# A change to a kernel

A Trainium2 kernel in raw Bass. Each change is traced through the code before it is run; then its result is given, and at the end why.

## The inputs

From the reference program:

~~~python
D_MODEL = 1024
BATCH = 1
SEQ = 512
DEPTH = 2
GRID_W = 64
CTX_LEN = 256
N_MIXERS = 2
N_FNET_LAYERS = (DEPTH + 1) // 2
N_RWKV_LAYERS = DEPTH // 2
N_VRES_LAYERS = N_RWKV_LAYERS - 1
FNET_GROUPS = 4
FNET_GROUP_DIM = D_MODEL // FNET_GROUPS
HEAD_SIZE = 64
N_HEADS = D_MODEL // HEAD_SIZE
D_DECAY_LORA = 64
D_AAA_LORA = 64
D_MV_LORA = 32
D_GATE_LORA = 128
N_DIRS = 2
N_EXPERTS = 16
D_EXPERT = 1024
CAPACITY_FACTOR = 2
NORM_EPS = 1e-6
LNX_EPS = 64e-5
CHUNK = 128
D_MIX = D_MODEL
GMLP_HEADS = 4
GMLP_HEAD_DIM = 64
GMLP_W = GMLP_HEADS * GMLP_HEAD_DIM
SSD_HEADS = 6
SSD_HEAD_DIM = 64
SSD_W = SSD_HEADS * SSD_HEAD_DIM
SSD_GROUPS = 2
SSD_STATE = 64
SSD_CONV = 4
SSD_XBC = SSD_W + 2 * SSD_GROUPS * SSD_STATE
MLA_HEADS = 6
MLA_NOPE = 64
MLA_ROPE = 32
MLA_V = 64
MLA_W = MLA_HEADS * MLA_V
MLA_Q_RANK = 384
MLA_KV_RANK = 256
ROPE_BASE = 10000.0
D_FF = 4 * D_MODEL
EPS = 1e-6
IN_WIDTHS = (2 * GMLP_W, SSD_W, SSD_XBC, SSD_HEADS, MLA_Q_RANK, MLA_KV_RANK, MLA_ROPE)
def setup_inputs(seed=0):
    out = dict(first_inputs(seed))
    for name, value in second_inputs(seed + 1).items():
        if name != "x":
            out[name + "_2"] = value
    return out
def setup_inputs(seed=0):
    import zlib
    import numpy as np
    out = dict(_drawn_inputs(seed))
    spreads = {}
    factors = {'ada_b': 3.055,
     'fnet_bo': 8.0,
     'rw_w1': 3.51,
     'rw_w2': 3.481,
     'rw_lnx_b': 8.0,
     'gmlp_v_norm_g_2': 8.0,
     'gmlp_b_s_2': 8.0,
     'ssd_conv_b_2': 2.832,
     'ssd_norm_g_2': 4.084,
     'mla_q_norm_g_2': 8.0,
     'mla_kv_norm_g_2': 8.0,
     'final_norm_g_2': 2.816}
    for name, (base, spread) in spreads.items():
        noise = np.random.default_rng([zlib.crc32(name.encode()), seed]).standard_normal(out[name].shape)
        drawn = base * np.exp(spread * noise) if base else spread * noise
        out[name] = __import__('jax').numpy.asarray(drawn.astype(out[name].dtype))
    for name, factor in factors.items():
        out[name] = (out[name] * factor).astype(out[name].dtype)
    return out
~~~

## The kernel

This version passes the check below. Parts that the changes do not touch are left out, as marked.

~~~python
import math
from contextlib import ExitStack
import numpy as np
import concourse.bass as bass
from concourse import mybir
F32 = mybir.dt.float32
F32R = mybir.dt.float32r
ALU = mybir.AluOpType
ACT = mybir.ActivationFunctionType
AX = mybir.AxisListType.X
P = 128
D = 1024
KT = D // P
TX, TC = 512, 256
TA = TX + TC
# ... lines 16 to 29 left out
    off, at = 0, {}
# ... lines 31 to 35 left out
        at[name] = off
# ... lines 37 to 39 left out
def weight_plan(a):
    plan = []
    def cols(name, src, width=256):
        n = src.shape[1]
        for i, c in enumerate(range(0, n, width)):
            plan.append((f"{name}.{i}", src[:, c:min(n, c + width)]))
    def ada(i):
        cols(f"ada{i}", a["ada_w"][i])
    def moe(i):
        plan.append((f"router{i}", a["moe_router"][i]))
        def part(nm, e):
            for r in range(2):
                for n in range(2):
                    plan.append((f"w{nm}{i}.{e}.{r}.{n}",
# ... lines 54 to 61 left out
    plan.append(("dftC", a["dftC"]))
    plan.append(("dftTc", a["dftTc"]))
    plan.append(("dftT.0", a["dftT"][:, 0:TX]))
    plan.append(("dftT.1", a["dftT"][:, TX:2 * TX]))
    cols("fwo", a["fnet_wo"][0])
    moe(0)
    ada(1)
    plan.append(("w1", a["w1cat"]))
    plan.append(("w2", a["w2cat"]))
    plan.append(("a1", a["a1cat"]))
    plan.append(("a2", a["a2cat"]))
    cols("wk", a["rw_wk"][0])
    cols("wv", a["rw_wv"][0])
    cols("wr", a["rw_wr"][0])
    plan.append(("g1", a["rw_g1"][0]))
    plan.append(("g2", a["rw_g2"][0]))
    for n in range(5):
        plan.append((f"hold.{n}", None))
    cols("wo", a["rw_wo"][0])
    moe(1)
    for l in range(2):
        w = a["w_in_2"][l]
# ... lines 84 to 95 stand in the diff
        for half in range(2):
            for i in range(8 * half, 8 * half + 8):
                plan.append((f"i{l}.m1.{i}", a["mlp_w1_2"][l, :, 256 * i:256 * i + 256]))
            for n in range(2):
                for r in range(4 * half, 4 * half + 4):
                    plan.append((f"i{l}.m2.{n}.{r}",
                                 a["mlp_w2_2"][l, 512 * r:512 * r + 512, 512 * n:512 * n + 512]))
    return plan
def build(nc, a, out, table):
    marks = {}
    ctx = ExitStack()
    with ctx:
        def sb(name, shape):
            return ctx.enter_context(nc.sbuf_tensor(name, shape, F32))
        def semaphore(name):
# ... lines 111 to 116 left out
        H, H_r = both("H", [P, KT, TA])
# ... lines 118 to 129 left out
        SCRW = 22900
        scr, scr_r = both("scr", [P, SCRW])
        ps = ctx.enter_context(nc.psum_tensor("ps", [P, 8, 512], F32))
        dram = {s: nc.dram_tensor(f"st_{s}", (P, KT, TA), F32).ap() for s in STREAMS}
        def S(off, *dims, of=scr):
            n = int(np.prod(dims))
            assert off + n <= SCRW, (off, dims)
            t = of[:, off:off + n]
            if len(dims) == 2:
                return t.rearrange("p (a b) -> p a b", b=dims[1])
            if len(dims) == 3:
                return t.rearrange("p (a b c) -> p a b c", b=dims[1], c=dims[2])
            if len(dims) == 4:
                return t.rearrange("p (a b c d) -> p a b c d", b=dims[1], c=dims[2], d=dims[3])
            return t
        sems = {
            "T": semaphore("tensor_done"), "V": semaphore("vector_done"),
            "A": semaphore("scalar_done"), "G": semaphore("pool_done"),
            "const": semaphore("constants_loaded"), "out": semaphore("output_stored"),
        }
        for i in range(NSLOT):
            sems[f"slot{i}"] = semaphore(f"weight_slot_{i}_loaded")
        for i in range(5):
            sems[f"st{i}"] = semaphore(f"stage_tile_{i}_stored_by_pool")
            sems[f"sa{i}"] = semaphore(f"stage_tile_{i}_stored_by_scalar")
        for i in range(2):
            sems[f"ld{i}"] = semaphore(f"chunk_buffer_{i}_loaded")
        sems["aux"] = semaphore("stage_constants_loaded")
        tensor_done, vector_done, scalar_done, pool_done = (sems[e] for e in "TVAG")
        inputs_in, constants_in, output_out = sems["const"], sems["aux"], sems["out"]
        count = dict.fromkeys(sems, 0)
        waited = {}
        def did(e, ins, name=None, by=1):
            count[e] += by
            if name is not None:
                assert name not in marks, name
                marks[name] = (e, count[e])
        def at(step):
            e, v = table.get(step, ("T", 1)) if not table else table[step]
            return sems[e], v
        def later(eng, step):
            e, v = table.get(step, ("T", 1)) if not table else table[step]
            fresh = waited.get((eng.engine, e), 0) < v
            if fresh:
                waited[eng.engine, e] = v
            return fresh
        def own(eng, e):
            waited[eng.engine, e] = count[e]
            return sems[e], count[e]
# ... lines 179 to 186 left out
        def bank(pe, key):
            b = nbank[0] % 8
            nbank[0] += 1
            if owner[b] is not None:
                if later(pe, "free." + owner[b]):
                    pe.wait_ge(*at("free." + owner[b]))
            owner[b] = key
            marks["bank." + key] = ("bank", b)
            return ps[:, b, :]
        def tile(eng, key):
            if later(eng, key):
                eng.wait_ge(*at(key))
            return ps[:, table["bank." + key][1] if table else 0, :]
        plan = weight_plan(a)
        place = {name: (i % NSLOT, src.shape if src is not None else None) for i, (name, src) in enumerate(plan)}
        def weight(pe, name, of=ring):
            if later(pe, "w." + name):
                pe.wait_ge(*at("w." + name))
            s, (rows, cols) = place[name]
            n = max(1, rows // P)
            return of[0:min(P, rows), s, 0:n * cols].rearrange("p (k c) -> p k c", c=cols)
        block = ctx.enter_context(nc.Block())
        @block.sync
        def _(sp):
            def load(dst, src, name):
                did("const", sp.dma_start(dst, src).then_inc(inputs_in, 16), by=16)
# ... lines 213 to 220 left out
            for i, (name, src) in enumerate(plan):
# ... lines 222 to 225 left out
                if i >= NSLOT:
                    if later(sp, "wf." + plan[i - NSLOT][0]):
                        sp.wait_ge(*at("wf." + plan[i - NSLOT][0]))
                rows, cols = src.shape
                n = max(1, rows // P)
                dst = ring[0:min(P, rows), i % NSLOT, 0:n * cols].rearrange("p (k c) -> p k c", c=cols)
                did(f"slot{i % NSLOT}", sp.dma_start(dst, src.rearrange("(k p) c -> p k c", p=min(P, rows))).then_inc(sems[f"slot{i % NSLOT}"], 16), "w." + name, by=16)
            if later(sp, "final"):
                sp.wait_ge(*at("final"))
            did("out", sp.dma_start(out.rearrange("(k p) t -> p k t", p=P), H[:, :, 0:TX]).then_inc(output_out, 16), by=16)
            sp.wait_ge(sems["out"], 16)
        V, A_, T_, G_ = "V", "A", "T", "G"
# ... lines 238 to 241 left out
        def residual_scalar(act, tag, segs, norm, tiles=range(KT)):
            w = sum(s[1] for s in segs)
            for m in tiles if norm in EARLY else ():
                if later(act, f"{tag}.x{m}"):
                    act.wait_ge(*at(f"{tag}.x{m}"))
                did(A_, act.activation(H[:, m, 0:w], X[:, m, 0:w], ACT.Square).then_inc(scalar_done, 1), f"{norm}.sq{m}")
        def norm_sum(dve, norm, k, w):
# ... lines 249 to 252 left out
            did(V, dve.tensor_tensor(H[:, 0, 0:w], H[:, 0, 0:w], H[:, k, 0:w], ALU.add).then_inc(vector_done, 1))
# ... lines 254 to 256 left out
        def norm_scalar(act, tag, segs, n, shift):
            w = sum(s[1] for s in segs)
            rs = small_rs
            for k in range(KT) if tag not in EARLY else ():
                did(A_, act.activation(H[:, k, 0:w], X[:, k, 0:w], ACT.Square).then_inc(scalar_done, 1), f"{tag}.sq{k}")
            for s0, sn in segs:
                t = tile(act, f"{tag}.ss{s0}")
                did(A_, act.activation(rs[:, s0:s0 + sn], t[:, 0:sn], ACT.Sqrt, bias=eps[:, 0:1], scale=1.0 / D).then_inc(scalar_done, 1), f"free.{tag}.ss{s0}")
# ... lines 265 to 272 left out
        def norm_tensor(pe, tag, segs):
            if later(pe, f"{tag}.sum"):
                pe.wait_ge(*at(f"{tag}.sum"))
            for s0, sn in segs:
                b = bank(pe, f"{tag}.ss{s0}")
                did(T_, pe.matmul(b[:, 0:sn], ones[:, :], H[:, 0, s0:s0 + sn], start=True, stop=True).then_inc(tensor_done, 1), f"{tag}.ss{s0}")
# ... lines 279 to 324 left out
        def ada_vector(dve, i):
# ... lines 326 to 335 left out
            for n in range(2):
                sc = ada[:, 24 * n + 8:24 * n + 16, :]
                g = vec[:, VEC["norm_g"] + 16 * i + 8 * n:VEC["norm_g"] + 16 * i + 8 * n + 8]
                did(V, dve.scalar_tensor_tensor(gsc[:, n, :, :], sc, 1.0,
                                                g.unsqueeze(2).to_broadcast([P, KT, 2]), ALU.add, ALU.mult).then_inc(vector_done, 1), f"gsc{i}.{n}")
            dve.wait_ge(*own(dve, V))
        def part(dve, i, n):
            t = tile(dve, f"ada{i}.{n}")
            o = VEC["ada_b"] + 48 * i + 12 * n
            did(V, dve.tensor_tensor(ada[:, 12 * n:12 * n + 12, :], t[:, 0:24].rearrange("p (m c) -> p m c", c=2),
                                     vec[:, o:o + 12].unsqueeze(2).to_broadcast([P, 12, 2]), ALU.add).then_inc(vector_done, 1), f"free.ada{i}.{n}")
# ... lines 347 to 404 left out
        def fnet_scalar(act):
            for tt in range(6):
                for g in range(1, 4, 2):
                    t = tile(act, f"f1.{tt}.{g}")
                    did(A_, act.activation(Z[:, tt, g, :], t, ACT.Copy).then_inc(scalar_done, 1), f"free.f1.{tt}.{g}")
        def fnet_vector(dve):
# ... lines 411 to 414 left out
            for s0, sn in (SEGS[1], SEGS[0]):
                for d in range(KT):
                    t = tile(dve, f"f2.{d}.{s0}")
                    did(V, dve.tensor_copy(H[:, d, s0:s0 + sn], t[:, 0:sn]).then_inc(vector_done, 1), f"free.f2.{d}.{s0}")
# ... lines 419 to 421 left out
            for k in range(KT):
                for i, (s0, sn) in enumerate(SEGS):
                    did(V, dve.tensor_scalar(X[:, k, s0:s0 + sn], X[:, k, s0:s0 + sn], fb[:, k, i:i + 1], None, ALU.add).then_inc(vector_done, 1))
# ... lines 425 to 1043 left out
        def rows(q):
            return slice(64 * q, 64 * q + 64)
# ... lines 1046 to 1078 left out
        def wkv_scalar(act):
# ... lines 1080 to 1090 left out
            did("sa0", act.dma_start(MD[:, :, :], a["md"].rearrange("p (d c) -> p d c", d=2)).then_inc(sems["sa0"], 16), by=16)
            did("sa0", act.dma_start(LM[:, :, :], a["lm"].rearrange("p (d c) -> p d c", d=2)).then_inc(sems["sa0"], 16), "wkvc", by=16)
            for u, d, c, img, first in steps[0]:
                for n, s in chunk_streams(d, False):
                    did(f"sa{1 + d}", act.dma_start(LD[:, d, n, :].rearrange("p (k t) -> p k t", t=CH),
                                                dram[s][:, :, c * CH:c * CH + CH]).then_inc(sems[f"sa{1 + d}"], 16), by=16)
# ... lines 1097 to 1099 left out
            for n, pair in enumerate(steps):
                for u, d, c, img, first in pair:
                    for q in range(2):
                        t = tile(act, f"T{u}.{q}")
                        did(A_, act.activation(odd(BKT[d], q), t.rearrange("p (h c) -> p h c", c=CH), ACT.Copy).then_inc(scalar_done, 1), f"free.T{u}.{q}")
                for l in range(1, LEVELS):
                    for u, d, c, img, first in pair:
                        for g in range(2):
                            t = tile(act, f"G{u}.{l}.{g}")
                            did(A_, act.activation(GT[d][:, 4 * g:4 * g + 4, :], pairs(t), ACT.Copy).then_inc(scalar_done, 1), f"free.G{u}.{l}.{g}")
                    if n + 1 < len(steps) and l >= 4:
                        exps(*steps[n + 1][l - 4])
                for u, d, c, img, first in pair:
                    for g in range(2):
                        t = tile(act, f"Q{u}.{g}")
                        did(A_, act.activation(QB[d][:, 4 * g:4 * g + 4, :], pairs(t), ACT.Copy).then_inc(scalar_done, 1), f"free.Q{u}.{g}")
                for u, d, c, img, first in pair:
                    for g in range(2):
                        t = pairs(tile(act, f"S{u}.{g}"))
                        for q in range(2):
                            did(A_, act.activation(odd(SV[d][rows(1 - q), 8 * g:8 * g + 8, :], q), t[rows(1 - q)], ACT.Copy).then_inc(scalar_done, 1))
                        marks[f"free.S{u}.{g}"] = (A_, count[A_])
        def wkv_vector(dve):
# ... lines 1123 to 1131 left out
            def scan(u, d, c, img, first):
# ... lines 1133 to 1136 left out
                did(V, dve.tensor_tensor_scan(cs, RST, lw, 0.0, ALU.mult, ALU.add).then_inc(vector_done, 1))
                dve.wait_ge(*own(dve, V))
                did(V, dve.tensor_tensor(EM, CS, ld[:, 4, :], ALU.subtract).then_inc(vector_done, 1), f"cs{u}")
            def tildes(u, d, c, img, first):
# ... lines 1141 to 1150 left out
                for q in range(2):
                    did(V, dve.tensor_tensor(b[rows(q), :, 1 - q, :], v3(ld[rows(q), 3, :]), v3(EN[rows(q)]), ALU.mult).then_inc(vector_done, 1))
                    did(V, dve.tensor_tensor(b[rows(q), :, q, :], v3(ld[rows(q), 0, :]), v3(EN[rows(q)]), ALU.mult).then_inc(vector_done, 1))
# ... lines 1154 to 1160 left out
            for n, pair in enumerate(steps):
# ... lines 1162 to 1169 left out
                for u, d, c, img, first in pair:
                    if later(dve, f"nm{u}.0"):
                        dve.wait_ge(*at(f"nm{u}.0"))
                    did(V, dve.tensor_tensor(XI[d][:, :, :], NM[d][0], idb, ALU.add).then_inc(vector_done, 1), f"xi{u}.0.0")
# ... lines 1174 to 1177 left out
                for u, d, c, img, first in pair:
                    for g in range(2):
                        t = tile(dve, f"V{u}.{g}")[0:64, :].rearrange("p (j q c) -> p j q c", q=2, c=CH)
                        for q in range(2):
                            did(V, dve.tensor_copy(odd(SV[d][rows(q), 8 * g:8 * g + 8, :], q), t[:, :, q, :]).then_inc(vector_done, 1))
                        marks[f"free.V{u}.{g}"] = (V, count[V])
                for l in range(1, LEVELS):
                    for u, d, c, img, first in pair:
                        for g in range(2):
                            t = pairs(tile(dve, f"P{u}.{l}.{g}"))
                            x = XI[d][:, 4 * g:4 * g + 4, :]
                            did(V, dve.tensor_tensor(x, t, x, ALU.add).then_inc(vector_done, 1), f"xi{u}.{l}.{g}")
# ... lines 1190 to 1207 left out
                for u, d, c, img, first in pair:
                    for g in range(2):
                        t = pairs(tile(dve, f"Z{u}.{g}"))
                        z = ZS[d][:, 4 * g:4 * g + 4, :]
                        did(V, dve.tensor_tensor(z, t, z, ALU.add).then_inc(vector_done, 1), f"free.Z{u}.{g}")
# ... lines 1213 to 1323 left out
        def post_pool(pool):
            for m in range(KT):
# ... lines 1326 to 1332 left out
                did(G_, pool.tensor_tensor(YC, YC, BV, ALU.add).then_inc(pool_done, 1))
                pool.wait_ge(*own(pool, G_))
                did(G_, pool.tensor_tensor(YA[:, m, :], YC, PL[m % 4][:, 4, :], ALU.mult).then_inc(pool_done, 1), f"yo.{m}")
        def post_vector(dve):
            def centre(m):
# ... lines 1338 to 1342 left out
                did(V, dve.scalar_tensor_tensor(YC, t, -1.0 / 64, YA[:, m, :], ALU.mult, ALU.add).then_inc(vector_done, 1), f"free.mu.{m}")
                t = tile(dve, f"bo.{m}")
                did(V, dve.tensor_tensor(BV, t, PL[m % 4][:, 3, :], ALU.mult).then_inc(vector_done, 1), f"free.bo.{m}")
            def bonus(m):
# ... lines 1347 to 1352 left out
                did(V, dve.tensor_tensor(pl[:, 1, :], pl[:, 1, :], pl[:, 2, :], ALU.add).then_inc(vector_done, 1))
# ... lines 1354 to 1371 left out
        def post_scalar(act):
            def loads(m):
                for n, s in enumerate(("r", "kd0", "kd1", "v", "g")):
                    did(f"sa{m % 4}", act.dma_start(PL[m % 4][:, n, :], dram[s][:, m, 0:TX]).then_inc(sems[f"sa{m % 4}"], 16), by=16)
# ... lines 1376 to 1423 left out
        CQ = S(4096, 3, TX)
        CKV = S(5632, 2, TX)
        QT = S(6656, 6, TX)
        KTT = S(9728, 6, TX)
        VT = S(12800, 4, 384)
        PB = S(14336, 2, 512)
        PTT = S(15360, 2, 512)
        TR = S(16384, 2, 512)
# ... lines 1432 to 1444 stand in the diff
            hk = f"n2{l}"
            for m in range(3):
                w = weight(pe, f"{t0}cq.{m // 2}")
                b = bank(pe, f"{t0}cq{m}")
                for k in range(KT):
                    if later(pe, f"{hk}.h{k}"):
                        pe.wait_ge(*at(f"{hk}.h{k}"))
                    ins = pe.matmul(b, w[:, k, (m % 2) * P:(m % 2) * P + P], H[:, k, 0:TX], start=k == 0, stop=k == KT - 1)
                did(T_, ins.then_inc(tensor_done, 1), f"{t0}cq{m}")
                if m:
                    marks[f"wf.{t0}cq.{m // 2}"] = (T_, count[T_])
            marks[f"wf.{t0}cq.0"] = marks[f"wf.{t0}cq.0"] if f"wf.{t0}cq.0" in marks else (T_, count[T_])
            w = weight(pe, f"{t0}ckv")
            for m in range(2):
                b = bank(pe, f"{t0}ckv{m}")
                for k in range(KT):
                    ins = pe.matmul(b, w[:, k, m * P:m * P + P], H[:, k, 0:TX], start=k == 0, stop=k == KT - 1)
# ... lines 1462 to 1472 stand in the diff
                for m in range(n):
                    if later(pe, f"{t0}q{nm}{m}"):
# ... lines 1475 to 1509 stand in the diff
                h, i = ORDER[n]
                if later(pe, f"{t0}qt{h}"):
                    pe.wait_ge(*at(f"{t0}qt{h}"))
                if later(pe, f"{t0}kt{h}"):
                    pe.wait_ge(*at(f"{t0}kt{h}"))
# ... lines 1515 to 1518 left out
                pe.matmul(b[:, 0:w], QT[0:96, h, i * P:i * P + P], KTT[0:96, h, 0:w], start=True, stop=False)
# ... lines 1520 to 1528 left out
            def value(n):
# ... lines 1530 to 1535 left out
                for j in range(i + 1):
                    ins = pe.matmul(b[rows(h % 2), 0:P], VT[:, j, 64 * h:64 * h + 64], PTT[:, n % 2, j * P:j * P + P],
# ... lines 1538 to 1547 left out
        def mla_scalar(act, l):
            t0 = f"i{l}."
            for nm, n, o in (("cq", 3, CQ), ("ckv", 2, CKV)):
                for m in range(n):
                    t = tile(act, f"{t0}{nm}{m}")
                    did(A_, act.activation(o[:, m, :], t, ACT.Copy).then_inc(scalar_done, 1), f"{t0}c{nm}{m}")
                    did(A_, act.activation(TQ[:, m + (3 if nm == "ckv" else 0), :], t, ACT.Square).then_inc(scalar_done, 1), f"{t0}q{nm}{m}")
                    marks[f"free.{t0}{nm}{m}"] = (A_, count[A_])
            for nm, n, c in (("cq", 384, 0), ("ckv", 256, 1)):
# ... lines 1557 to 1564 stand in the diff
            def soft(n):
                h, i = ORDER[n]
                w = (i + 1) * P
                t = tile(act, f"{t0}sc{n}")
                if later(act, f"{t0}mx{n}"):
# ... lines 1570 to 1575 left out
            def turned(n):
# ... lines 1577 to 1582 left out
                did(A_, act.activation(PTT[:, n % 2, 0:w], t[:, 0:w], ACT.Copy).then_inc(scalar_done, 1), f"free.{t0}pt{n}")
            N = len(ORDER)
            for n in range(N + 1):
                if n < N:
                    soft(n)
                if n >= 1:
                    turned(n - 1)
        def mla_vector(dve, l):
# ... lines 1591 to 1599 stand in the diff
            did(V, dve.tensor_copy(KTT[HR, :, :], KW[HR, :].unsqueeze(1).to_broadcast([32, 6, TX])).then_inc(vector_done, 1))
            for nm, n, c, o, g in (("cq", 3, 0, CQ, "qg"), ("ckv", 2, 1, CKV, "kvg")):
                if later(dve, f"free.{t0}s{nm}"):
                    dve.wait_ge(*at(f"free.{t0}s{nm}"))
                did(V, dve.reciprocal(RC[:, c, :], RC[:, c, :]).then_inc(vector_done, 1))
                dve.wait_ge(*own(dve, V))
                for m in range(n):
                    if later(dve, f"{t0}c{nm}{m}"):
                        dve.wait_ge(*at(f"{t0}c{nm}{m}"))
                    did(V, dve.scalar_tensor_tensor(o[:, m, :], o[:, m, :], col(g, n * l + m), RC[:, c, :],
                                                    ALU.mult, ALU.mult).then_inc(vector_done, 1))
# ... lines 1611 to 1626 stand in the diff
                w = (i + 1) * P
                t = tile(dve, f"{t0}sc{n}")
                did(V, dve.tensor_reduce(AST[:, 0, n:n + 1], t[:, 0:w], AX, ALU.max).then_inc(vector_done, 1))
                dve.wait_ge(*own(dve, V))
                did(V, dve.tensor_scalar(AST[:, 1, n:n + 1], AST[:, 0, n:n + 1], -SCALE, None, ALU.mult).then_inc(vector_done, 1), f"{t0}mx{n}")
# ... lines 1632 to 1639 left out
            def outv(n):
                h, i = ORDER[n]
                t = tile(dve, f"{t0}o{n}")
                did(V, dve.tensor_copy(MIX[rows(h % 2), 5 + h // 2, i * P:i * P + P], t[rows(h % 2), 0:P]).then_inc(vector_done, 1), f"free.{t0}o{n}")
# ... lines 1644 to 1658 left out
        def gmlp_pool(pool, l):
            did("aux", pool.dma_start(WST, a["wsT"][l].rearrange("h s t -> s h t")).then_inc(constants_in, 16), by=16)
            did("aux", pool.dma_start(GBC, a["vng"][l]).then_inc(constants_in, 16), by=16)
            did("aux", pool.dma_start(GB, a["gbs"][l].rearrange("p (m t) -> p m t", t=P)).then_inc(constants_in, 16), by=16)
            did("aux", pool.dma_start(CAUS, a["caus"]).then_inc(constants_in, 16), f"gmc{l}", by=16)
# ... lines 1664 to 1702 left out
        def gmlp_vector(dve, l):
# ... lines 1704 to 1722 left out
            for m in range(2):
                t = tile(dve, f"{t0}gm{m}").rearrange("p (c t) -> p c t", t=P)
                mm = MIX[:, m, :].rearrange("p (c t) -> p c t", t=P)
                did(V, dve.tensor_tensor(mm, t, GB[:, m, :].unsqueeze(1).to_broadcast([P, 4, P]), ALU.add).then_inc(vector_done, 1), f"free.{t0}gm{m}")
# ... lines 1727 to 1741 left out
        DTW = [scr[0:6, 5632 + 512 * n:6144 + 512 * n] for n in range(5)]
        SEL6 = scr[0:6, 8192 - 2560:8192 - 2560 + 768]
# ... lines 1744 to 1746 left out
        SM6 = small[0:6, 64:68]
        CAU2 = S(21792, P)
        SE = S(5632 + 2560 - 1024, 2, 512)
        def ssd_pool(pool, l):
# ... lines 1751 to 1756 stand in the diff
            did("aux", pool.dma_start(H[0:6, 1, 0:512], a["rst128"]).then_inc(constants_in, 16), f"ssd2{l}", by=16)
        HF = H[:, :, :].rearrange("p k t -> p (k t)")
        DT = [HF[0:6, 2 * TA + 512 * n:2 * TA + 512 * n + 512] for n in range(5)]
        SELH = HF[0:6, 0:768].rearrange("p (h c) -> p h c", c=P)
        RS6 = HF[0:6, TA:TA + 512]
# ... lines 1762 to 1773 stand in the diff
                    b = bank(pe, f"{t0}{nm}{m}")
                    for k in range(KT):
                        ins = pe.matmul(b, w[:, k, (m % 2) * P:(m % 2) * P + P], H[:, k, 0:TX], start=k == 0, stop=k == KT - 1)
                    did(T_, ins.then_inc(tensor_done, 1), f"{t0}{nm}{m}")
                    if m % 2 or m == n - 1:
                        marks[f"wf.{t0}{nm}.{m // 2}"] = (T_, count[T_])
# ... lines 1780 to 1802 left out
            for g in range(2):
                b = bank(pe, f"{t0}cb{g}")
                for c in range(4):
                    ins = pe.matmul(b[:, c * P:c * P + P], XBC[rows(g), 3, c * P:c * P + P], XBC[rows(g), 4, c * P:c * P + P],
# ... lines 1807 to 1844 left out
        def ssd_scalar(act, l):
# ... lines 1846 to 1853 left out
            did(A_, act.activation(small[0:6, 70:71], SM6[:, 2 + l:3 + l], ACT.Exp).then_inc(scalar_done, 1), f"{t0}ln")
# ... lines 1855 to 1861 left out
            for h in range(6):
                t = tile(act, f"{t0}ab{h}")
                did(A_, act.activation(ABS[:, h, :], t, ACT.Copy).then_inc(scalar_done, 1), f"free.{t0}ab{h}")
            for c in range(4):
                t = tile(act, f"{t0}tok{c}")
                did(A_, act.activation(TOK[:, c, :], t, ACT.Copy).then_inc(scalar_done, 1), f"free.{t0}tok{c}")
# ... lines 1868 to 1882 left out
        def DTB(l):
            return [scr[0:6, 17408 + 512 * n:17920 + 512 * n] for n in range(2)]
        def ssd_vector(dve, l):
            t0 = f"i{l}."
# ... lines 1887 to 1894 stand in the diff
                t = tile(dve, f"{t0}xbc{m}")
                did(V, dve.tensor_copy(RAW[:, m, :], t).then_inc(vector_done, 1), f"free.{t0}xbc{m}")
                dve.wait_ge(*own(dve, V))
                cw = [col("convw", 20 * l + 5 * j + m) for j in range(4)]
                did(V, dve.tensor_scalar(XBC[:, m, :], RAW[:, m, :], cw[3], col("convb", 5 * l + m), ALU.mult, ALU.add).then_inc(vector_done, 1))
                for j in (2, 1, 0):
                    s = 3 - j
                    dve.wait_ge(*own(dve, V))
                    did(V, dve.scalar_tensor_tensor(XBC[:, m, s:TX], RAW[:, m, 0:TX - s], cw[j], XBC[:, m, s:TX],
                                                    ALU.mult, ALU.add).then_inc(vector_done, 1))
                marks[f"{t0}cv{m}"] = (V, count[V])
            if later(dve, f"{t0}ln"):
                dve.wait_ge(*at(f"{t0}ln"))
# ... lines 1908 to 1911 left out
            did(V, dve.scalar_tensor_tensor(DT[3], y0, 0.0, y1, ALU.max, ALU.add).then_inc(vector_done, 1))
# ... lines 1913 to 1915 left out
            did(V, dve.tensor_tensor_scan(DT[4], RS6, DT[0], 0.0, ALU.mult, ALU.add).then_inc(vector_done, 1), f"{t0}ac")
# ... lines 1917 to 1957 left out
            for c in range(4):
# ... lines 1959 to 1962 left out
                for g in range(2):
                    dd = DEC[rows(g), 1, 6 * c + 3 * g:6 * c + 3 * g + 3].unsqueeze(2).to_broadcast([64, 3, 64])
                    did(V, dve.tensor_tensor(STT_[rows(g), :].rearrange("p (h c) -> p h c", c=64),
                                             HS[rows(g), c, :].rearrange("p (h c) -> p h c", c=64), dd, ALU.mult).then_inc(vector_done, 1))
                dve.wait_ge(*own(dve, V))
                did(V, dve.tensor_tensor(HS[:, c + 1, :], t[:, 0:192], STT_, ALU.add).then_inc(vector_done, 1), f"free.{t0}st{c}")
                dve.wait_ge(*own(dve, V))
            marks[f"{t0}hs"] = (V, count[V])
            for m in range(3):
# ... lines 1972 to 1974 left out
                for q in range(2):
                    if later(dve, f"{t0}ea{2 * m + q}"):
                        dve.wait_ge(*at(f"{t0}ea{2 * m + q}"))
                    did(V, dve.tensor_tensor(MIX[rows(q), 2 + m, :], to[rows(q), :], ABS[rows(q), 2 * m + q, :], ALU.mult).then_inc(vector_done, 1))
                marks[f"free.{t0}yo{m}"] = (V, count[V])
                dve.wait_ge(*own(dve, V))
                did(V, dve.tensor_tensor(y, ta, y, ALU.add).then_inc(vector_done, 1), f"free.{t0}ya{m}")
                dve.wait_ge(*own(dve, V))
                did(V, dve.scalar_tensor_tensor(y, XBC[:, m, :], col("ssdd", 3 * l + m), y, ALU.mult, ALU.add).then_inc(vector_done, 1))
# ... lines 1984 to 2059 left out
        def mlp_scalar(act, l):
            t0 = f"i{l}."
            slots = mlp_slots(l)
            def high_weights(j):
# ... lines 2064 to 2066 left out
                if j >= 2:
                    if later(act, "wf." + slots[j - 2][4]):
                        act.wait_ge(*at("wf." + slots[j - 2][4]))
                did(A_, act.activation(WHI[j % 2], ring[:, place[name][0], :], ACT.Copy).then_inc(scalar_done, 1), f"wh.{name}")
            high_weights(0)
            for k in range(KT):
                did(A_, act.activation(HHI[:, k, :], H[:, k, 0:TX], ACT.Copy).then_inc(scalar_done, 1), f"{t0}hh{k}")
            high_weights(1)
            for j, (half, kind, i, n, name) in enumerate(slots):
                if kind == 1:
# ... lines 2077 to 2082 left out
                    for f in (16 * half + 2 * i, 16 * half + 2 * i + 1):
                        if later(act, f"{t0}rl{f}"):
                            act.wait_ge(*at(f"{t0}rl{f}"))
                        if half and f == 16:
                            if later(act, f"wf.{slots[15][4]}"):
                                act.wait_ge(*at(f"wf.{slots[15][4]}"))
                        did(A_, act.activation(HBH[:, f % 16, :], RL[:, f % 2, :], ACT.Copy).then_inc(scalar_done, 1), f"{t0}hbh{f}")
# ... lines 2090 to 2093 left out
        def mlp_vector(dve, l):
# ... lines 2095 to 2103 left out
            for k in range(KT):
                if later(dve, f"{t0}hh{k}"):
                    dve.wait_ge(*at(f"{t0}hh{k}"))
                did(V, dve.tensor_tensor(H_r[:, k, 0:TX], H[:, k, 0:TX], HHI[:, k, :].bitcast(F32), ALU.subtract).then_inc(vector_done, 1), f"{t0}hl{k}")
# ... lines 2108 to 2170 left out
        def _(dve):
# ... lines 2172 to 2178 left out
            did(V, dve.tensor_scalar(small[:, 32:40], vec[:, VEC["ka"]:VEC["ka"] + 8], -1.0, 1.0, ALU.mult, ALU.add).then_inc(vector_done, 1))
            for st in stages():
# ... lines 2181 to 2186 left out
                elif st == "fg":
                    norm_vector(dve, st, XSEG, vgain("final_g", 0), False)
                    dve.wait_ge(*own(dve, V))
                    for k in range(KT):
                        did(V, dve.tensor_copy(X[:, k, 0:TX], H[:, k, 0:TX]).then_inc(vector_done, 1))
# ... lines 2192 to 2195 left out
                elif st == "end":
                    if STOP is None:
                        norm_vector(dve, st, XSEG, vgain("fin2", 0), False)
                    else:
# ... lines 2200 to 2204 left out
                        did(V, dve.tensor_copy(H[:, :, 0:TX], X[:, :, 0:TX]).then_inc(vector_done, 1))
# ... lines 2206 to 2293 left out
def constants():
# ... lines 2295 to 2315 left out
    for d in range(2):
        strict, incl = (s < t, s <= t) if d == 0 else (s > t, s >= t)
        md.append(np.tile(np.concatenate([strict, incl], 1), (2, 1)))
        for l in range(LEVELS):
            lo, hi = (s >> l, t >> l) if d == 0 else (t >> l, s >> l)
            lm.append(np.tile((lo % 2 == 0) & (hi == lo + 1), (2, 1)))
    c["md"] = np.concatenate(md, 1)
    c["lm"] = np.concatenate(lm, 1)
# ... lines 2324 to 2328 left out
    c["sel6"] = c["sel6"].reshape(6, -1)
    inv = np.power(np.float32(10000.0), -np.arange(16, dtype=f) / np.float32(16))
    ang = np.arange(TX, dtype=f)[None] * inv[:, None].astype(f)
    co, si = np.cos(ang.astype(np.float64)), np.sin(ang.astype(np.float64))
    c["rope"] = np.concatenate([np.concatenate([co, co], 0), np.concatenate([-si, si], 0)], 1)
# ... lines 2334 to 2336 left out
def layout(x):
    c = constants()
    n = {k: np.asarray(v) for k, v in x.items()}
    parts = {
        "norm_g": feature_cols(n["norm_g"].reshape(4, D)), "fnet_bo": feature_cols(n["fnet_bo"]),
        "mix": feature_cols(n["rw_mix"][0]), "w0": feature_cols(n["rw_w0"][0]), "a0": feature_cols(n["rw_a0"][0]),
        "kk": feature_cols(n["rw_kk"]), "ka": feature_cols(n["rw_ka"]), "rk": feature_cols(n["rw_rk"].reshape(1, D)),
# ... lines 2344 to 2346 left out
        "convw": feature_cols(n["ssd_conv_w_2"].reshape(8, 640)), "convb": feature_cols(n["ssd_conv_b_2"]),
        "ssdg": feature_cols(n["ssd_norm_g_2"]), "qg": feature_cols(n["mla_q_norm_g_2"]),
        "kvg": feature_cols(n["mla_kv_norm_g_2"]), "ssdd": feature_cols(np.repeat(n["ssd_d_2"], 64, axis=1)),
        "c": np.stack([feature_cols(n["c"]), feature_cols(n["c_ctx"][None])], 2).reshape(P, 16), "iop": c.pop("iop"), "selc": c.pop("selc"),
    }
    vecs = np.zeros((P, NVEC), np.float32)
    for k, v in parts.items():
# ... lines 2354 to 2372 stand in the diff
def kernel(**inputs):
    import concourse.bacc as bacc
    from concourse.bass_utils import run_bass_kernel_spmd
    arrays = layout(inputs)
    table = {}
    for _ in range(2):
# ... lines 2379 to 2381 left out
        out = nc.dram_tensor("outT", (D, TX), F32, kind="ExternalOutput").ap()
# ... lines 2383 to 2385 left out
~~~

## The check

Each version is built for the chip and then run in the instruction-level simulator with its race detector on. The run must end, and the outputs must be finite and agree with the reference within bounds. A version can fail by a data race, a semaphore race, a deadlock, NaN or inf, wrong values, a read of memory that it has not written, or a refusal by the build. The simulator fills memory that was never written with NaN and refuses most reads of bytes that still belong to an earlier tile.

## Change 1, to the kernel above

~~~diff
--- before.py
+++ after.py
@@ -84,12 +84,10 @@
         cols(f"i{l}.cq", w[:, 1542:1926])
         plan.append((f"i{l}.ckv", w[:, 1926:2182]))
         plan.append((f"i{l}.kr", a["krcat"][l]))
-        plan.append((f"i{l}.qb", a["mla_w_qb_2"][l]))
-        plan.append((f"i{l}.qs", a["qbsw"][l]))
-        plan.append((f"i{l}.kvb", a["mla_w_kvb_2"][l]))
+        cols(f"i{l}.qb", a["qbcat"][l], 512)
+        plan.append((f"i{l}.kvb", a["kvbcat"][l]))
         plan.append((f"i{l}.v", w[:, 256:512]))
         plan.append((f"i{l}.u", w[:, 0:256]))
-        plan.append((f"i{l}.dt", w[:, 1536:1542]))
         cols(f"i{l}.xbc", w[:, 896:1536])
         cols(f"i{l}.z", w[:, 512:896])
         cols(f"i{l}.wout", a["w_out_2"][l])
@@ -1432,13 +1430,17 @@
         TQ = S(17408, 5, 512)
         RC = S(19968, 2, 512)
         KW = S(20992, 512)
+        KX = S(17408, 2, 512)
+        DTR = scr[0:6, 22140:22652]
         NEG = S(21504, P)
         AST = S(21632, 4, 24)
         SCALE = 1.0 / math.sqrt(96.0)
         HR = slice(64, 96)
+        HS_ = slice(96, 128)
         ORDER = [(h, i) for h in range(6) for i in range(4)]
         def mla_pool(pool, l):
-            did("aux", pool.dma_start(TR[HR, :, :], a["rope"].rearrange("p (s t) -> p s t", s=2)).then_inc(constants_in, 16), by=16)
+            did("aux", pool.dma_start(TR[HR, 0, :], a["rope"][:, 0:TX]).then_inc(constants_in, 16), by=16)
+            did("aux", pool.dma_start(TR[HS_, 0, :], a["rope"][:, TX:2 * TX]).then_inc(constants_in, 16), by=16)
             did("aux", pool.dma_start(NEG, a["neg"]).then_inc(constants_in, 16), f"mlac{l}", by=16)
         def mla_tensor(pe, l):
             t0 = f"i{l}."
@@ -1462,11 +1464,10 @@
                 did(T_, ins.then_inc(tensor_done, 1), f"{t0}ckv{m}")
             marks[f"wf.{t0}ckv"] = (T_, count[T_])
             w = weight(pe, f"{t0}kr")
-            for s in range(2):
-                b = bank(pe, f"{t0}kr{s}")
-                for k in range(KT):
-                    ins = pe.matmul(b[HR, :], w[:, k, 32 * s:32 * s + 32], H[:, k, 0:TX], start=k == 0, stop=k == KT - 1)
-                did(T_, ins.then_inc(tensor_done, 1), f"{t0}kr{s}")
+            b = bank(pe, f"{t0}kr")
+            for k in range(KT):
+                ins = pe.matmul(b, w[:, k, :], H[:, k, 0:TX], start=k == 0, stop=k == KT - 1)
+            did(T_, ins.then_inc(tensor_done, 1), f"{t0}kr")
             marks[f"wf.{t0}kr"] = (T_, count[T_])
             for nm, n in (("cq", 3), ("ckv", 2)):
                 b = bank(pe, f"{t0}s{nm}")
@@ -1475,35 +1476,28 @@
                         pe.wait_ge(*at(f"{t0}q{nm}{m}"))
                     ins = pe.matmul(b, ones[:, :], TQ[:, m + (3 if nm == "ckv" else 0), :], start=m == 0, stop=m == n - 1)
                 did(T_, ins.then_inc(tensor_done, 1), f"{t0}s{nm}")
-            w = weight(pe, f"{t0}qb")
-            w2 = weight(pe, f"{t0}qs")
             for h in range(6):
+                w = weight(pe, f"{t0}qb.{h // 4}")
                 b = bank(pe, f"{t0}q{h}")
-                b2 = bank(pe, f"{t0}qw{h}")
                 if later(pe, f"{t0}ncq"):
                     pe.wait_ge(*at(f"{t0}ncq"))
                 for k in range(3):
-                    ins = pe.matmul(b[0:96, :], w[:, k, 96 * h:96 * h + 96], CQ[:, k, :], start=k == 0, stop=k == 2)
+                    ins = pe.matmul(b, w[:, k, P * (h % 4):P * (h % 4) + P], CQ[:, k, :], start=k == 0, stop=k == 2)
                 did(T_, ins.then_inc(tensor_done, 1), f"{t0}q{h}")
-                for k in range(3):
-                    ins = pe.matmul(b2[HR, :], w2[:, k, 32 * h:32 * h + 32], CQ[:, k, :], start=k == 0, stop=k == 2)
-                did(T_, ins.then_inc(tensor_done, 1), f"{t0}qw{h}")
-            marks[f"wf.{t0}qb"] = (T_, count[T_])
-            marks[f"wf.{t0}qs"] = (T_, count[T_])
+                if h in (3, 5):
+                    marks[f"wf.{t0}qb.{h // 4}"] = (T_, count[T_])
             w = weight(pe, f"{t0}kvb")
             if later(pe, f"{t0}nckv"):
                 pe.wait_ge(*at(f"{t0}nckv"))
-            for h in range(6):
-                b = bank(pe, f"{t0}k{h}")
+            for j in range(3):
+                b = bank(pe, f"{t0}k{j}")
                 for k in range(2):
-                    ins = pe.matmul(b[0:64, :], w[:, k, 128 * h:128 * h + 64], CKV[:, k, :], start=k == 0, stop=k == 1)
-                did(T_, ins.then_inc(tensor_done, 1), f"{t0}k{h}")
+                    ins = pe.matmul(b, w[:, k, P * j:P * j + P], CKV[:, k, :], start=k == 0, stop=k == 1)
+                did(T_, ins.then_inc(tensor_done, 1), f"{t0}k{j}")
             for tt in range(4):
                 b = bank(pe, f"{t0}vt{tt}")
                 for k in range(2):
-                    rhs = w[:, k, :].rearrange("p (h s c) -> p h s c", s=2, c=64)[:, :, 1, :]
-                    ins = pe.matmul(b[:, 0:384].rearrange("p (h c) -> p h c", c=64), CKV[:, k, tt * P:tt * P + P], rhs,
-                                    start=k == 0, stop=k == 1)
+                    ins = pe.matmul(b[:, 0:384], CKV[:, k, tt * P:tt * P + P], w[:, k, 384:768], start=k == 0, stop=k == 1)
                 did(T_, ins.then_inc(tensor_done, 1), f"{t0}vt{tt}")
             marks[f"wf.{t0}kvb"] = (T_, count[T_])
             def score(n):
@@ -1557,8 +1551,13 @@
                 t = tile(act, f"{t0}s{nm}")
                 did(A_, act.activation(RC[:, c, :], t, ACT.Sqrt, bias=eps[:, 0:1], scale=1.0 / n).then_inc(scalar_done, 1), f"free.{t0}s{nm}")
             for h in range(6):
-                t = tile(act, f"{t0}k{h}")
-                did(A_, act.activation(KTT[0:64, h, :], t[0:64, :], ACT.Copy).then_inc(scalar_done, 1), f"free.{t0}k{h}")
+                t = tile(act, f"{t0}q{h}")
+                did(A_, act.activation(QT[0:64, h, :], t[0:64, :], ACT.Copy).then_inc(scalar_done, 1), f"{t0}qn{h}")
+            for j in range(3):
+                t = tile(act, f"{t0}k{j}")
+                for q in range(2):
+                    did(A_, act.activation(KTT[0:64, 2 * j + q, :], t[rows(q), :], ACT.Copy).then_inc(scalar_done, 1))
+                marks[f"free.{t0}k{j}"] = marks[f"{t0}kt{2 * j}"] = marks[f"{t0}kt{2 * j + 1}"] = (A_, count[A_])
             for tt in range(4):
                 t = tile(act, f"{t0}vt{tt}")
                 did(A_, act.activation(VT[:, tt, :], t[:, 0:384], ACT.Copy).then_inc(scalar_done, 1), f"free.{t0}vt{tt}")
@@ -1591,9 +1590,10 @@
             t0 = f"i{l}."
             if later(dve, f"mlac{l}"):
                 dve.wait_ge(*at(f"mlac{l}"))
-            for s in range(2):
-                t = tile(dve, f"{t0}kr{s}")
-                did(V, dve.tensor_tensor(TQ[HR, s, :] if False else KTT[HR, s, :], t[HR, :], TR[HR, s, :], ALU.mult).then_inc(vector_done, 1), f"free.{t0}kr{s}")
+            t = tile(dve, f"{t0}kr")
+            did(V, dve.tensor_copy(DTR, t[0:6, :]).then_inc(vector_done, 1), f"{t0}dtr")
+            did(V, dve.tensor_tensor(KTT[HR, 0, :], t[HR, :], TR[HR, 0, :], ALU.mult).then_inc(vector_done, 1))
+            did(V, dve.tensor_tensor(KTT[HR, 1, :], t[HS_, :], TR[HS_, 0, :], ALU.mult).then_inc(vector_done, 1), f"free.{t0}kr")
             dve.wait_ge(*own(dve, V))
             did(V, dve.tensor_tensor(KW[HR, :], KTT[HR, 0, :], KTT[HR, 1, :], ALU.add).then_inc(vector_done, 1))
             dve.wait_ge(*own(dve, V))
@@ -1611,16 +1611,12 @@
                 marks[f"{t0}n{nm}"] = (V, count[V])
             for h in range(6):
                 t = tile(dve, f"{t0}q{h}")
-                did(V, dve.tensor_copy(QT[0:64, h, :], t[0:64, :]).then_inc(vector_done, 1))
-                did(V, dve.tensor_tensor(QT[HR, h, :], t[HR, :], TR[HR, 0, :], ALU.mult).then_inc(vector_done, 1), f"free.{t0}q{h}")
-                t = tile(dve, f"{t0}qw{h}")
-                if h:
-                    dve.wait_ge(*own(dve, V))
-                did(V, dve.tensor_tensor(KW[HR, :], t[HR, :], TR[HR, 1, :], ALU.mult).then_inc(vector_done, 1), f"free.{t0}qw{h}")
+                did(V, dve.tensor_tensor(QT[HR, h, :], t[HR, :], TR[HR, 0, :], ALU.mult).then_inc(vector_done, 1))
+                if later(dve, f"{t0}qn{h}"):
+                    dve.wait_ge(*at(f"{t0}qn{h}"))
+                did(V, dve.tensor_tensor(KX[HR, h % 2, :], t[HS_, :], TR[HS_, 0, :], ALU.mult).then_inc(vector_done, 1), f"free.{t0}q{h}")
                 dve.wait_ge(*own(dve, V))
-                did(V, dve.tensor_tensor(QT[HR, h, :], QT[HR, h, :], KW[HR, :], ALU.add).then_inc(vector_done, 1), f"{t0}qt{h}")
-            for h in range(6):
-                marks[f"{t0}kt{h}"] = (A_, 0)
+                did(V, dve.tensor_tensor(QT[HR, h, :], QT[HR, h, :], KX[HR, h % 2, :], ALU.add).then_inc(vector_done, 1), f"{t0}qt{h}")
             N = len(ORDER)
             def mx(n):
                 h, i = ORDER[n]
@@ -1751,6 +1747,8 @@
             did("aux", pool.dma_start(SM6, a["sm6"]).then_inc(constants_in, 16), by=16)
             did("aux", pool.dma_start(CAU2, a["caus"]).then_inc(constants_in, 16), by=16)
             did("aux", pool.dma_start(small[0:6, 72:74], a["sm6"][:, 0:2]).then_inc(constants_in, 16), f"ssc{l}", by=16)
+            if later(pool, f"i{l}.ln"):
+                pool.wait_ge(*at(f"i{l}.ln"))
             if later(pool, f"i{l}.sdt"):
                 pool.wait_ge(*at(f"i{l}.sdt"))
             did("aux", pool.dma_start(H[0:6, 0, 0:768], a["sel6"]).then_inc(constants_in, 16), by=16)
@@ -1762,12 +1760,6 @@
         SEH = HF[:, 5120:6144].rearrange("p (b n) -> p b n", b=2)
         def ssd_tensor(pe, l):
             t0 = f"i{l}."
-            w = weight(pe, f"{t0}dt")
-            b = bank(pe, f"{t0}dt")
-            for k in range(KT):
-                ins = pe.matmul(b[0:6, :], w[:, k, :], H[:, k, 0:TX], start=k == 0, stop=k == KT - 1)
-            did(T_, ins.then_inc(tensor_done, 1), f"{t0}dt")
-            marks[f"wf.{t0}dt"] = (T_, count[T_])
             for nm, n in (("xbc", 5), ("z", 3)):
                 for m in range(n):
                     w = weight(pe, f"{t0}{nm}.{m // 2}")
@@ -1887,8 +1879,7 @@
             y0, y1 = DTB(l)
             if later(dve, f"ssc{l}"):
                 dve.wait_ge(*at(f"ssc{l}"))
-            t = tile(dve, f"{t0}dt")
-            did(V, dve.tensor_scalar(y0, t[0:6, :], SM6[:, l:l + 1], None, ALU.add).then_inc(vector_done, 1), f"free.{t0}dt")
+            did(V, dve.tensor_scalar(y0, DTR, SM6[:, l:l + 1], None, ALU.add).then_inc(vector_done, 1))
             dve.wait_ge(*own(dve, V))
             did(V, dve.scalar_tensor_tensor(y1, y0, -1.0, y0, ALU.mult, ALU.max).then_inc(vector_done, 1), f"{t0}ady")
             for m in range(5):
@@ -2354,19 +2345,23 @@
         vecs[:, VEC[k]:VEC[k] + v.shape[1]] = v
     w_in, qb = n["w_in_2"], n["mla_w_qb_2"].reshape(2, 384, 6, 96)
     kr = w_in[:, :, 2182:2214]
+    krcat = np.zeros((2, D, P), np.float32)
+    krcat[:, :, 0:6], krcat[:, :, 64:96] = w_in[:, :, 1536:1542], kr
+    krcat[:, :, 96:112], krcat[:, :, 112:128] = kr[:, :, 16:], kr[:, :, :16]
     arrays = {
         "vecs": vecs, "xT": n["x"][0].T, "ctxT": n["ctx"][0].T,
         "w1cat": n["rw_w1"][0].transpose(1, 0, 2).reshape(D, P), "a1cat": n["rw_a1"][0].transpose(1, 0, 2).reshape(D, P),
         "w2cat": n["rw_w2"][0].reshape(P, D), "a2cat": n["rw_a2"][0].reshape(P, D),
-        "krcat": np.concatenate([kr, kr[:, :, 16:], kr[:, :, :16]], 2),
-        "qbsw": np.concatenate([qb[..., 80:96], qb[..., 64:80]], 3).reshape(2, 384, 192),
+        "krcat": krcat,
+        "kvbcat": n["mla_w_kvb_2"].reshape(2, 256, 6, 2, 64).transpose(0, 1, 3, 2, 4).reshape(2, 256, 768),
+        "qbcat": np.concatenate([qb, qb[..., 80:96], qb[..., 64:80]], 3).reshape(2, 384, 768),
         "wsT": n["gmlp_w_s_2"].transpose(0, 1, 3, 2),
         "vng": np.repeat(n["gmlp_v_norm_g_2"][:, None, :], P, axis=1),
         "gbs": np.repeat(n["gmlp_b_s_2"].reshape(2, 2, 2, 128).transpose(0, 2, 1, 3).reshape(2, 2, 256), 64, axis=1),
         "sm6": np.concatenate([n["ssd_dt_bias_2"].T, n["ssd_a_log_2"].T], 1),
     }
     for k in ("ada_w", "fnet_wo", "rw_wr", "rw_wk", "rw_wv", "rw_wo", "rw_g1", "rw_g2", "moe_router", "moe_wg",
-              "moe_wu", "moe_wd", "w_in_2", "mla_w_qb_2", "mla_w_kvb_2", "w_out_2", "mlp_w1_2", "mlp_w2_2"):
+              "moe_wu", "moe_wd", "w_in_2", "w_out_2", "mlp_w1_2", "mlp_w2_2"):
         arrays[k] = n[k]
     arrays.update(c)
     return {k: np.ascontiguousarray(v) for k, v in arrays.items()}
~~~

### Trace

1. The diff, hunk by hunk.
 - Plan: `qb` becomes `qb.0`/`qb.1` (512 and 256 columns); `qs` and `dt` go; `kvb` comes from `kvbcat`.
 - Buffers: `KX` at 17408 (2x512), `DTR` at 22140..22652 on partitions 0-5, `HS_` 96-127. The rope table lands as two DMAs.
 - PE `kr`: one 128-column matmul group replaces two.
 - PE `q`/`k`/`vt`: q fills 128 partitions, k has three tiles, v uses `w[:, k, 384:768]`.
 - ACT: copies QT[0:64] and KTT[0:64] from half tiles, with new marks `qn` and `kt`.
 - DVE: kr, `DTR` and the q rope change.
 - SSD: pool waits on `ln`; the PE `dt` block goes; `y0` reads `DTR`.
 - Host: `krcat`, `qbcat`, `kvbcat`.

2. Weight shapes. `qb.0` is 384x512, so n=3 and 1536 words; `qb.1` is 3x256=768; `kvb` is 2x768=1536, as before; `kr` is 8x128=1024. The w1 tiles of the passing plan fill 8x256=2048 words, so all fit. h=0..3 read `qb.0` at columns 128(h%4); h=4 and 5 read `qb.1` at 0 and 128, the last ending at 256. Marks come at h=3 and h=5, one for each name. Four plan entries become three, so later slots shift by one; `place` and `wf.` both follow plan order, and PE use order agrees. Closed.

3. Host layouts. `qbcat` per head is 96 columns, then 80:96, then 64:80, so partitions 96-127 hold the swapped halves. `kvbcat` transposes (6,2,64) to (2,6,64): k heads occupy columns 0:384 and v heads 384:768. k tile j=2 covers columns 256:384, heads 4 and 5, which matches KTT index 2j+q. `krcat` puts dt in 0:6, kr in 64:96 and swapped kr in 96:128. The rope halves are [co,co] and [-si,si], now on partitions 64 and 96. The sum is the former one.

4. Do operands legally change partitions? `tensor_tensor(KTT[HR, 1, :], t[HS_, :], TR[HS_, 0, :])` has both inputs at 96 and its output at 64; one input is PSUM and one SBUF. The final add has QT and KX both at 64. ACT moves `t[rows(1)]`, partitions 64-127, to 0-63 on one start address per operand. All outputs go to SBUF. The two-SBUF-input quadrant hazard of the Trainium skill's VectorE page does not arise.

5. Banks. In order: cq0-2, ckv0-1, kr, scq, sckv are eight allocations; q0-q2 take the cq banks, q3-q4 the ckv banks and q5 the kr bank. `free.{t0}kr` is marked on the last DVE reader, after the `DTR` copy. k0 and k1 take the s banks; k2 takes q0's, vt0 q1's, vt3 q4's. Is there a cycle? ACT waits on q0, which waits on `ncq` from DVE, which needs only the Sqrt that ACT issued earlier. DVE at h=0 waits `qn0` from ACT, which needs only the q0 matmul. PE k2 needs `free.q0` from DVE. No loop forms.

6. Do ACT and DVE collide in a q bank? ACT reads `t[0:64]`, quadrants 0 and 1. DVE's first op reads `t[HR]`, quadrant 2, before the `qn` wait, so both may run together. The skill's PSUM page says different quadrants of one bank run clean, and that the collision unit is bank times quadrant. The second DVE op reads quadrant 3 after `qn{h}`. `free.{t0}q{h}` belongs to that second op, so PE reuses the bank only after ACT is done. Disjoint; closed on that page's statement.

7. `KX` overlays TQ rows 0 and 1. PE reads TQ in scq and sckv, issued before q0; the PE page states matmuls complete in program order, so DVE's wait on q0 covers those reads. Reuse: KX[0] is written at h=0 and read by the h=0 add; `own` at h=1 covers that add; h=2 rewrites KX[0] afterwards. The last trip, h=5, rewrites KX[1] after the h=3 add was covered at h=4. Inside one trip, `own` separates both products from the add.

8. QT and KTT before score. `qt{h}` is DVE's add, after `qn{h}`, so it covers QT partitions 0-95. `kt` is now ACT's count after both half copies of tile j, waited by PE. KTT[HR,:,:] is DVE's broadcast, issued earlier than `qt0`. KTT[HR, 0:2] is scratch until then, while ACT writes only partitions 0-63. ACT writing QT follows q{h}, hence `ncq`, hence DVE's earlier work. All bytes read have writers.

9. `DTR` must survive until the SSD stage. Its end, 22652, is below 22900. Named neighbours: NEG ends at 21632, AST at 21728, CAU2 at 21920; none reaches 22140. Some gmlp and SSD buffer offsets are in omitted lines, so their extents cannot be added up. DVE both writes and reads `DTR`, with many `own` waits between.

10. The removed `dt` tile took DVE's wait on PE with it. Before it writes `y0` at 17408, does any PE read remain there? DVE consumed the last earlier PE tiles (`o`, `gm`), and PE completion is in order, so the MLA and gmlp matmuls are over for whichever of them precedes.

11. The removed bank also changes aux ordering. Formerly dt, xbc0-4 and z0-2 made nine allocations, so z2 waited for `free.dt`, which followed DVE's `ssc` wait. Now eight remain, and that ordering may vanish. Can sel6's increments of `aux` meet the `ssc` wait? Pool now waits `i{l}.ln` after issuing the `ssc` DMAs. `ln` is ACT's Exp on SM6, and DVE waits on it before DT; the `ady` mark comes after DVE's `ssc` wait. The ACT wait lines before `ln` are left out, but a softplus input cannot precede `ady`. So the new line restores the order.

12. Does that wait deadlock? Pool needs `ln`; `ln` needs SM6, already issued, and `y1` from DVE, which needs `ssc` and `DTR`. DT and the scans that use sel6 come after `ln`. No circle.

13. The MLA aux count rises from two DMAs to three, with `mlac` on the last, so its value covers both rope halves. The table is rebuilt from marks, so the constant is not stale.

14. Weighing. No definite fault appears. The riskiest new accesses are the concurrent PSUM reads of the q tile, closed by the quadrant split and by the `qn` wait before `free.q`, and `DTR`'s long life over partly unprinted buffers. The aux ordering is closed by the added `ln` wait. The forecast is a pass, with remaining risk in a race around the SSD aux loads or `DTR`.

Verdict before the run: it passes the check (chance of passing: 74 in 100).

### Result

The version passed the check. It also gave the right result on a Trainium2 chip.

## Why change 1 passed

A near version failed with a semaphore race:

~~~text
SemaphoreRace: Pool (I-28364) increments semaphore 126:stage_constants_loaded from 224 to 240 and is not ordered after DVE (I-23143)'s wait for it >= 224, which can be met by Pool (I-28360) (incremented it to 192), Pool (I-28361) (incremented it to 208), Pool (I-28362) (incremented it to 224) and also by Pool (I-28361) (incremented it to 208), Pool (I-28362) (incremented it to 224) and this update: on hardware the wait may pass after either.
~~~

From that version to this one:

~~~diff
--- before.py
+++ after.py
@@ -1748,4 +1748,6 @@
             did("aux", pool.dma_start(CAU2, a["caus"]).then_inc(constants_in, 16), by=16)
             did("aux", pool.dma_start(small[0:6, 72:74], a["sm6"][:, 0:2]).then_inc(constants_in, 16), f"ssc{l}", by=16)
+            if later(pool, f"i{l}.ln"):
+                pool.wait_ge(*at(f"i{l}.ln"))
             if later(pool, f"i{l}.sdt"):
                 pool.wait_ge(*at(f"i{l}.sdt"))
~~~

The easiest place to break was the count on `stage_constants_loaded`. DVE waits on `ssc{l}` before `y0` reads `SM6`; Pool then adds 16 with the `sel6` load. The removed `dt` block had helped order the two: nine banks were taken there, so `z2` reused the bank of `dt` and needed `free.{t0}dt`, which follows the `ssc` wait. With `DTR` eight banks remain and that link goes. (The mark `sdt` is in left-out lines, so its place after `z2` is likely.)

The line that keeps it right is `if later(pool, f"i{l}.ln"):` with its `wait_ge`. `ln` is an ACT instruction that likely follows `ady`, a DVE step after the `ssc` wait.

The near version has only the `sdt` wait. Its message names Pool I-28364 raising the count from 224 to 240, unordered after DVE I-23143's wait for 224. I-28360 to I-28362 raise it to 192, 208 and 224, matching the three `ssc` loads; I-28364 is likely `sel6`. The rule behind the message: a later increment must be ordered after a wait that it could help meet, or after the increments that the wait counted; here it was ordered after neither. The Trainium skill's DMA page gives the reason: with two DMAs in flight on one semaphore, early engine completions can fill the count.

The trace in hindsight. Step 11 decided it: nine allocations become eight, and the `ln` wait restores the order; the near run confirms this.

False: step 2, "later slots shift by one": the plan loses one entry per layer, so by two after the second layer's `dt`. Step 5, "needs only the Sqrt": before `ncq` DVE also waits on `mlac{l}`, the `kr` tile and `{t0}c{nm}{m}`; none needs q0, so no cycle. Step 12, "the scans that use sel6": the printed scan reads `RS6`, loaded from `rst128`.

Steps 9 to 12 rest partly on left-out lines: buffers around `DTR`, stage order, and ACT's waits before `ln`. The passing run settles the doubts over `DTR` and the `aux` loads for this version; the chip's right result agrees.

To carry over. When a change removes a PSUM tile, recount the bank reuse and see which waits on a shared DMA semaphore it had ordered; then find the line that orders the next increment after the older wait, or after the increments that this wait counted.
